# A change to a kernel

A Trainium2 kernel in Tile. Each change is traced through the code before it is run; then its result is given, and at the end why.

## The inputs

From the reference program:

~~~python
D_MODEL = 2048
BATCH = 1
SEQ = 256
DEPTH = 1
DEC_BATCH = 8
DEC_SEQ = 1
PAST_LEN = 2048
PAGE_SIZE = 128
D_MIX = D_MODEL
D_A = D_MIX // 2
D_B = D_MIX - D_A
H_A = 4
DK = D_A // H_A
DV = D_A // H_A
G_B = 8
CONV_W = 3
D_FF = 5504
CHUNK = 64
GATE_CAP = 15.0
EPS = 1e-6
D_IN_TOT = 4 * D_A + 2 * H_A + 3 * D_B
kernel_name = "hymba_mlstm_shortconv_macaron_step"
_drawn_inputs = setup_inputs
def setup_inputs(seed: int = 0) -> dict:
    key = jax.random.key(seed)
    ks = iter(jax.random.split(key, 32))
    f32 = jnp.float32
    def nrm(shape, scale):
        return jax.random.normal(next(ks), shape, f32) * scale
    def gain(shape):
        return 1.0 + nrm(shape, 0.05)
    b_in = jax.random.normal(next(ks), (DEPTH, H_A), f32) * 0.1
    b_fg = 3.0 + jax.random.normal(next(ks), (DEPTH, H_A), f32) * 0.1
    return {
        "x_prompt": nrm((BATCH, SEQ, D_MODEL), 1.0),
        "x_sample": nrm((DEC_BATCH, DEC_SEQ, D_MODEL), 1.0),
        "state_mlstm_C": nrm((DEPTH, DEC_BATCH, H_A, DK, DV), 0.1),
        "state_mlstm_n": nrm((DEPTH, DEC_BATCH, H_A, DK), 0.1),
        "state_mlstm_m": nrm((DEPTH, DEC_BATCH, H_A), 1.0),
        "state_conv": nrm((DEPTH, DEC_BATCH, CONV_W - 1, D_B), 1.0),
        "norm_ffn1": gain((DEPTH, D_MODEL)),
        "ffn1_gate": nrm((DEPTH, D_MODEL, D_FF), D_MODEL ** -0.5),
        "ffn1_up": nrm((DEPTH, D_MODEL, D_FF), D_MODEL ** -0.5),
        "ffn1_down": nrm((DEPTH, D_FF, D_MODEL), D_FF ** -0.5),
        "norm_mix": gain((DEPTH, D_MODEL)),
        "w_in": nrm((DEPTH, D_MODEL, D_IN_TOT), D_MODEL ** -0.5),
        "b_gates": jnp.concatenate([b_in, b_fg], axis=-1),
        "conv_w": nrm((DEPTH, CONV_W, D_B), CONV_W ** -0.5),
        "conv_b": nrm((DEPTH, D_B), 0.02),
        "norm_mlstm": gain((DEPTH, D_A)),
        "norm_conv": gain((DEPTH, D_B)),
        "w_out": nrm((DEPTH, D_MIX, D_MODEL), D_MIX ** -0.5),
        "norm_ffn2": gain((DEPTH, D_MODEL)),
        "ffn2_gate": nrm((DEPTH, D_MODEL, D_FF), D_MODEL ** -0.5),
        "ffn2_up": nrm((DEPTH, D_MODEL, D_FF), D_MODEL ** -0.5),
        "ffn2_down": nrm((DEPTH, D_FF, D_MODEL), D_FF ** -0.5),
        "norm_final": gain((D_MODEL,)),
    }
def setup_inputs(seed=0):
    import zlib
    import numpy as np
    out = dict(_drawn_inputs(seed))
    spreads = {}
    factors = {'conv_b': 4.82, 'norm_mlstm': 3.775, 'norm_ffn2': 3.65}
    for name, (base, spread) in spreads.items():
        noise = np.random.default_rng([zlib.crc32(name.encode()), seed]).standard_normal(out[name].shape)
        drawn = base * np.exp(spread * noise) if base else spread * noise
        out[name] = __import__('jax').numpy.asarray(drawn.astype(out[name].dtype))
    for name, factor in factors.items():
        out[name] = (out[name] * factor).astype(out[name].dtype)
    return out
~~~

## The kernel

This version passes the check below. Parts that the changes do not touch are left out, as marked.

~~~python
from contextlib import ExitStack
import concourse.bass as bass
import concourse.tile as tile
from concourse import mybir
from concourse.masks import make_identity
from concourse._compat import with_exitstack
F32 = mybir.dt.float32
F32R = mybir.dt.float32r
F16 = mybir.dt.float16
AF = mybir.ActivationFunctionType
ALU = mybir.AluOpType
D = 2048
KB = D // 128
SEQ = 256
NS = 8
T = SEQ + NS
DFF = 5504
NFB = DFF // 128
HALVES = (range(0, 22), range(22, NFB))
DA = 1024
NH = 4
HD = 256
EPS = 1e-6
CAP = 15.0
WK = 8
WARM = 8
SW, SX, S3 = 2.0**14, 2.0**8, 2.0**8
SA = {"1": 2.0**9, "2": 2.0**7}
SEEN = 16
SUMS = (2.0**20, 2.0**60)
SQUARES = (2.0, 2.0**29)
NSTAT = 320
FIRST = [(0, 1), (1, 1)] + [(k, 2) for k in range(2, KB, 2)]
V_N1, V_MIX, V_N2, V_FIN = 0, 16, 32, 48
V_ML, V_NC, V_CB, V_CW = 64, 72, 80, 88
NV = 112
Q, K, V, O, GB, GC, XC = (8 * i for i in range(7))
def head_blocks(hd):
    return [p + 2 * hd + i for p in (Q, K, V) for i in range(2)]
def conv_blocks(cb):
    return [GC + cb, XC + cb, GB + cb]
MIX_ORDER = "h0 c0 c1 h1 c2 c3 h2 c4 c5 h3 c6 c7 o0 o1 o2 o3 o4 o5 o6 o7".split()
def mix_blocks(item):
    n = int(item[1])
    return {"h": head_blocks, "c": conv_blocks, "o": lambda ob: [O + ob]}[item[0]](n)
def weight_plan(a):
    plan = []
    def add(key, src, n, m=128):
        parts = -(-n // WK)
        cut = [n * i // parts for i in range(parts + 1)]
        for k0, k1 in zip(cut, cut[1:]):
            plan.append((key, src[:, k0:k1, :], k1 - k0, m, False))
    def ffn(layer, first):
        gu, d = a[f"w{layer}gu"], a[f"w{layer}d"]
        for half, blocks in enumerate(HALVES):
            for j in blocks:
                if j >= first:
                    add((layer, "g", j), gu[j, 0], KB)
                    add((layer, "u", j), gu[j, 1], KB)
            for db in range(KB):
                b0, b1 = blocks[0], blocks[-1] + 1
                add((layer, "d", half, db), d[db][:, b0:b1, :], b1 - b0)
    four = a["w1gu"][0:2].rearrange("j g p k m -> p (j g) k m")
    for k0, n in FIRST:
        plan.append(("four", four[:, :, k0 : k0 + n, :], 4 * n, 128, True))
    ffn("1", 2)
    add("gates", a["wg"], KB, 64)
    for item in MIX_ORDER:
        for b in mix_blocks(item):
            add(("in", b), a["win"][b], KB)
    for db in range(KB):
        add(("out", db), a["wout"][db], KB)
    ffn("2", 0)
    return plan
def hymba_step(tc: tile.TileContext, a: dict):
    with tc.tile_pool(name="verdict", bufs=1) as pool:
        bad = pool.tile([1, 1], mybir.dt.int32, name="bad")
        step(tc, a, bad)
        again = tc.nc.values_load(bad, min_val=0, max_val=1)
    with tc.If(again > 0):
        step(tc, a)
@with_exitstack
def step(ctx: ExitStack, tc: tile.TileContext, a: dict, bad=None):
    nc = tc.nc
    PSUM = bass.MemoryType.PSUM
    half_size = bad is not None
    PART = F16 if half_size else F32R
    sw, sx, s3 = (SW, SX, S3) if half_size else (1.0, 1.0, 1.0)
    sa = SA if half_size else {"1": 1.0, "2": 1.0}
    AHEAD = 5 if half_size else 3
    const = ctx.enter_context(tc.tile_pool(name="const", bufs=1))
    hpool = ctx.enter_context(tc.tile_pool(name="hpool", bufs=1))
    xpool = ctx.enter_context(tc.tile_pool(name="xpool", bufs=1))
    wpool = ctx.enter_context(tc.tile_pool(name="wpool", bufs=3))
    tmp = ctx.enter_context(tc.tile_pool(name="tmp", bufs=2))
    psum = ctx.enter_context(tc.tile_pool(name="psum", bufs=4, space=PSUM))
    vecs = const.tile([128, NV], F32, name="vecs")
    h = []
    hpair = []
    for kb in range(0, KB, 2):
        t = hpool.tile([128, 2, T], F32, name=f"h{kb}", tag=f"h{kb}")
        hpair.append(t)
        h += [t[:, 0, :], t[:, 1, :]]
    bg = const.tile([64, 1], F32, name="bg")
    nc.gpsimd.dma_start(bg, a["bg"])
    ctx.enter_context(tc.manual_schedule())
    nc.scalar.dma_start(h[0], a["xt"][:, 0, :])
    nc.scalar.dma_start(vecs, a["vecs"])
    ones = const.tile([128, 128], F32, name="ones")
    nc.vector.memset(ones, 1.0)
    warm = const.tile([128, 1], F32, name="warm")
    nc.vector.memset(warm, 0.0)
    nc.scalar.copy(warm, warm)
    for _ in range(WARM):
        idle = psum.tile([128, 512], F32, tag="ps", name="idle", bufs=8)
        nc.tensor.matmul(idle[:, :128], ones, ones, start=True, stop=True)
    zeros = const.tile([128, SEQ], F32, name="zeros")
    nc.vector.memset(zeros, 0.0)
    rs, eps = {}, {}
    for n, g in ((D, 1.0 / (sw * sx)), (D, 1.0), (HD, 1.0), (128, 1.0)):
        rs[n, g] = s = (g / (2.0 * n)) ** (1.0 / 3.0)
        eps[n, g] = const.tile([128, 1], F32, name=f"eps{n}_{g}")
        nc.vector.memset(eps[n, g], EPS / (s * s))
    gains = vecs
    if half_size:
        gains = const.tile([128, V_FIN], F32, name="gains")
        nc.vector.tensor_scalar_mul(gains, vecs[:, :V_FIN], sx)
    ident = const.tile([128, 128], F32, name="ident")
    make_identity(nc, ident)
    plan = weight_plan(a)
    ready = []
    def high(dst, src, scale=1.0):
        if half_size or not isinstance(scale, float):
            nc.scalar.activation(dst, src, AF.Copy, scale=scale)
        else:
            nc.scalar.copy(dst, src)
    def low(dst, src, hi, scale=1.0):
        hi = hi if half_size else hi.bitcast(F32)
        if half_size or not isinstance(scale, float):
            nc.vector.scalar_tensor_tensor(
                dst, src, scale, hi, op0=ALU.mult, op1=ALU.subtract
            )
        else:
            nc.vector.tensor_tensor(dst, src, hi, op=ALU.subtract)
    def fetch():
        if not plan:
            return
        key, src, n, m, four = plan.pop(0)
        raw = wpool.tile([128, WK, 128], F32, tag="wraw", name="wraw", bufs=AHEAD + 1)[:, :n, :m]
        dst = raw.rearrange("p (f k) m -> p f k m", f=4) if four else raw
        nc.sync.dma_start(dst, src)
        hi = wpool.tile([128, WK, 128], PART, tag="whi", name="whi", bufs=AHEAD + 1)
        high(hi[:, :n, :m], raw, sw)
        lo = wpool.tile([128, WK, 128], PART, tag="wlo", name="wlo", bufs=AHEAD + 1)
        low(lo[:, :n, :m], raw, hi[:, :n, :m], sw)
        ready.append((key, hi, lo, n))
    seq, agenda = [0], {}
    def at(delta, fn, *args):
        agenda.setdefault(int(seq[0]) + delta, []).append((fn, args))
    def tick(step=None):
        if step is None:
            seq[0] = int(seq[0]) + 1
        else:
            seq[0] += step
        for fn, args in agenda.pop(seq[0], []):
            fn(*args)
    def bank():
        return psum.tile([128, 512], F32, tag="ps", name="ps", bufs=8)
    def three(ps, wh, wl, xk, first, last):
        nc.tensor.matmul(ps, wh, xk[:, 0, :], start=first, stop=False)
        nc.tensor.matmul(ps, wh, xk[:, 1, :], start=False, stop=False)
        nc.tensor.matmul(ps, wl, xk[:, 0, :], start=False, stop=last)
    def product(key, x, order, m=128):
# ... lines 174 to 176 left out
        while k < len(order):
            while plan and len(ready) < AHEAD:
                fetch()
            got, hi, lo, n = ready.pop(0)
# ... lines 181 to 210 left out
    def t264(tag, bufs=2, p=128):
        return tmp.tile([p, T], F32, tag=tag, name=tag, bufs=bufs)
    def split(dst, src, scale):
        high(dst[:, 0, :], src, scale)
        low(dst[:, 1, :], src, dst[:, 0, :], scale)
    stat = squares = None
    stats, norms, verdicts = [], [], []
    if half_size:
        stat = const.tile([128, NSTAT], F32, name="stat")
        nc.gpsimd.memset(stat, 2.0 * SUMS[0])
        squares = const.tile([128, 8], F32, name="squares")
    def watch(ps, rows=None):
        if half_size:
            j = len(stats)
            stats.append(j)
            for r in rows or [slice(0, 128)]:
                nc.vector.tensor_reduce(
                    stat[r, j : j + 1], ps[r, T - SEEN : T], axis=mybir.AxisListType.X,
                    op=ALU.add, apply_absolute_value=True,
                )
    def watch_norm(ssum):
        if half_size:
            j = 2 * len(norms)
            norms.append(j)
            for i, op in enumerate((ALU.min, ALU.add)):
                nc.vector.tensor_reduce(
                    squares[:, j + i : j + i + 1], ssum, axis=mybir.AxisListType.X, op=op
                )
    def judge(x, bounds):
        n = x.shape[-1]
        ok = tmp.tile([128, NSTAT], F32, tag="ok", name="ok", bufs=1)[:, :n]
        nc.vector.tensor_scalar(ok, x, bounds[0], None, op0=ALU.is_ge)
        nc.vector.scalar_tensor_tensor(
            ok, x, bounds[1], ok, op0=ALU.is_le, op1=ALU.mult
        )
        all_ok = const.tile([128, 1], F32, name=f"verdict{len(verdicts)}")
        nc.vector.tensor_reduce(all_ok, ok, axis=mybir.AxisListType.X, op=ALU.min)
        verdicts.append(all_ok)
    def rsqrt(out, ssum, n, g=1.0, later=False):
        s = rs[n, g]
        y = t264("rs_y", 1)
        w = ssum.shape[-1]
        nc.scalar.activation(
            y[:, :w], ssum, AF.Abs_reciprocal_sqrt, bias=eps[n, g], scale=1.0 / (n * s * s)
        )
        def newton():
            q = t264("rs_q", 1)
            nc.vector.scalar_tensor_tensor(
                q[:, :w], y[:, :w], -1.0, y[:, :w], op0=ALU.mult, op1=ALU.mult
            )
            nc.vector.scalar_tensor_tensor(
                q[:, :w], ssum, n * EPS, q[:, :w], op0=ALU.add, op1=ALU.mult
            )
            nc.vector.scalar_tensor_tensor(
                out, q[:, :w], 3.0 * n * s * s, y[:, :w], op0=ALU.add, op1=ALU.mult
            )
        if later:
            return newton
        newton()
    def column_sums(*src):
        ps = bank()[:, : src[0].shape[-1]]
        for i, s in enumerate(src):
            nc.tensor.matmul(ps, ones, s, start=(i == 0), stop=(i == len(src) - 1))
        return ps
    class Norm:
        def __init__(self, tag, col):
            self.tag, self.col, self.x, self.acc = tag, col, [None] * KB, None
        def block(self, kb, by_act=False):
            self.cut(kb)
            self.square(kb, by_act)
        def cut(self, kb):
            x = xpool.tile([128, 2, T], PART, tag=f"x{kb}", name=f"x{self.tag}{kb}")
            split(x, h[kb], gains[:, self.col + kb : self.col + kb + 1])
            self.x[kb] = x
            return x
        def square(self, kb, by_act=False):
            new = self.acc is None
            sq = t264("acc", 1) if new else t264("sq")
            if by_act:
                nc.scalar.activation(sq, h[kb], AF.Square)
            else:
                nc.gpsimd.tensor_tensor(sq, h[kb], h[kb], op=ALU.mult)
            if new:
                self.acc = sq
            else:
                nc.gpsimd.tensor_tensor(self.acc, self.acc, sq, op=ALU.add)
        def finish(self, *rest, last=False):
            self.r = t264("rstd", 1)
            self.ssum = column_sums(self.acc, *rest)
            rsqrt(self.r, self.ssum, D, 1.0 if last else 1.0 / (sw * sx))
            if not last:
                at(2, watch_norm, self.ssum)
    def ffn(layer, norm, done, start=None):
        with tc.tile_pool(name=f"act_{norm.tag}", bufs=1) as apool:
            first = True
            for half, blocks in enumerate(HALVES):
                act = {}
                for i, j in enumerate(blocks):
# ... lines 309 to 328 left out
                    t = apool.tile([128, 2, T], PART, tag=f"a{i}", name=f"a{i}")
# ... lines 330 to 332 left out
                for db in range(KB):
                    ps = product((layer, "d", half, db), act, list(blocks))
                    nc.vector.scalar_tensor_tensor(
                        h[db], ps, 0.5 / (sw * sa[layer]), h[db], op0=ALU.mult, op1=ALU.add
                    )
                    if half == 1:
# ... lines 339 to 341 left out
    def ahead(part):
        k0, n = part
        if k0:
            nc.sync.dma_start(
                hpair[k0 // 2][:, k0 % 2 : k0 % 2 + n, :], a["xt"][:, k0 : k0 + n, :]
            )
        for kb in range(k0, k0 + n):
            n1.block(kb, kb % 2 == 0)
    nm = Norm("m", V_MIX)
    ffn("1", n1, nm.block, lambda: products4(n1.x, ahead))
    n2 = Norm("2", V_N2)
    mix(tc, a, nm, n2, h, dict(
        const=const, tmp=tmp, psum=psum, ident=ident, ones=ones, zeros=zeros, vecs=vecs, bg=bg,
        product=product, split=split, rsqrt=rsqrt, column_sums=column_sums, t264=t264,
        bank=bank, at=at, tick=tick, watch=watch, high=high, low=low, PART=PART, s3=s3,
        out_scale=1.0 / (sw * s3),
    ))
    nf = Norm("f", V_FIN)
    def done(kb):
        gain = vecs[:, V_FIN + kb : V_FIN + kb + 1]
        if kb < KB - 1:
            nf.square(kb)
            nc.scalar.activation(h[kb], h[kb], AF.Copy, scale=gain)
        else:
            sq = t264("sq")
            nc.vector.tensor_tensor(sq, h[kb], h[kb], op=ALU.mult)
            nf.finish(sq, last=True)
            nc.scalar.activation(h[kb], h[kb], AF.Copy, scale=gain)
    early = []
    def judge_early():
        early.append(len(stats))
        judge(stat[:, : early[0]], SUMS)
    if half_size:
        at(2 * NFB + 2 * KB - 8, judge_early)
    ffn("2", n2, done)
# ... lines 377 to 382 left out
    if half_size:
        watch_norm(nf.ssum)
        judge(stat[:, early[0] : len(stats)], SUMS)
        judge(squares, SQUARES)
        ps = bank()[:1, :1]
        for i, v in enumerate(verdicts):
            nc.tensor.matmul(
                ps, v, ones[:, :1], start=(i == 0), stop=(i == len(verdicts) - 1)
            )
        some = const.tile([1, 1], F32, name="some")
        nc.vector.tensor_scalar(some, ps, 128.0 * len(verdicts) - 0.5, None, op0=ALU.is_lt)
        nc.vector.tensor_copy(bad, some)
def mix(tc, a, nm, n2, h, e):
# ... lines 396 to 398 left out
    ident, bg = e["ident"], e["bg"]
    product, split, rsqrt, column_sums, t264 = (
        e["product"], e["split"], e["rsqrt"], e["column_sums"], e["t264"])
    bank, at, tick = e["bank"], e["at"], e["tick"]
    watch, high, low, PART = e["watch"], e["high"], e["low"], e["PART"]
    all_k = range(KB)
    def project(b, out=None, tag="ta"):
        ps = product(("in", b), nm.x, all_k)
        z = out if out is not None else t264(tag)
        nc.vector.tensor_tensor(z, ps, nm.r, op=ALU.mult)
        watch(ps)
        return z
    outer = ExitStack()
    keep = outer.enter_context(tc.tile_pool(name="keep", bufs=1))
    x3 = [None] * 16
    for cb in range(8):
        x3[8 + cb] = keep.tile([128, 2, T], PART, tag=f"yb{cb}", name=f"yb{cb}")
    ha = [keep.tile([128, 2, T], F32, tag=f"ha{i}", name=f"ha{i}") for i in range(NH)]
    inner = ExitStack()
    mp = inner.enter_context(tc.tile_pool(name="mixp", bufs=1))
    psg = product("gates", nm.x, all_k, m=64)
    nm.finish()
    zg = t264("ta", p=64)
    nc.vector.tensor_tensor(zg, psg, nm.r[:64], op=ALU.mult)
    watch(psg, [slice(0, 4), slice(32, 36)])
    bg15 = const.tile([64, 1], F32, name="bg15")
    nc.vector.tensor_scalar_mul(bg15, bg, 1.0 / CAP)
    gl = mp.tile([64, T], F32, name="gl")
    la, lb, lc = (t264(tag, p=64) for tag in ("tb", "tc", "yc"))
    f = slice(32, 64)
    rows = mp.tile([8, 2 * HD + 2], F32, tag="r", name="rows")
    rows = rows[:4, : 2 * SEQ].rearrange("p (j t) -> p j t", j=2)
    drows = tc.dram_tile([4, 2, SEQ], F32, name="drows")
    icol = mp.tile([128, 2, 4], F32, name="icol")
    sm = mp.tile([8, 6, 4], F32, name="sm")
    mi, ms, si, wi, em, rd = (sm[:, i, :] for i in range(6))
    m0 = mp.tile([8, 4], F32, name="m0")
    nc.gpsimd.dma_start(m0, a["m0"])
    buf = mp.tile([128, 8, NS, 2], F32, name="buf")
    nc.gpsimd.dma_start(buf, a["conv0"])
    cvp = mp.tile([128, 8, 2], F32, name="cvp")
    cvs = mp.tile([128, 8, NS, 2], F32, name="cvs")
    def gates_cap():
        nc.scalar.activation(zg, zg, AF.Tanh, bias=bg15, scale=1.0 / CAP)
        nc.vector.tensor_scalar_mul(gl, zg, CAP)
        nc.scalar.activation(la[f], gl[f], AF.Abs)
        nc.scalar.activation(la[f], la[f], AF.Exp, scale=-1.0)
    def gates_log():
        nc.vector.tensor_scalar_add(lb[f], la[f], 2.0)
        nc.vector.reciprocal(lb[f], lb[f])
        nc.vector.tensor_tensor(la[f], la[f], lb[f], op=ALU.mult)
        nc.vector.tensor_tensor(lb[f], la[f], la[f], op=ALU.mult)
        nc.vector.tensor_scalar_mul(lc[f], lb[f], 1.0 / 15.0)
    def gates_series():
        for n in (13, 11, 9, 7, 5, 3):
            nc.vector.scalar_tensor_tensor(
                lc[f], lc[f], 1.0 / n, lb[f], op0=ALU.add, op1=ALU.mult
            )
    def gates_rows():
        nc.vector.scalar_tensor_tensor(lc[f], lc[f], 1.0, la[f], op0=ALU.add, op1=ALU.mult)
        nc.vector.tensor_scalar_min(lb[f], gl[f], 0.0)
        nc.vector.scalar_tensor_tensor(gl[f], lc[f], -2.0, lb[f], op0=ALU.mult, op1=ALU.add)
        nc.vector.tensor_copy(rows[:, 0, :], gl[32:36, :SEQ])
        nc.vector.tensor_tensor_scan(
            rows[:, 1, :], rows[:, 0, :], gl[0:4, :SEQ], 0.0, op0=ALU.add, op1=ALU.max
        )
        nc.gpsimd.dma_start(drows, rows)
        nc.gpsimd.dma_start(a["m_p"], rows[:, 1, SEQ - 1 : SEQ])
    def gates_by_token():
        pst = bank()
        for sb in range(2):
# ... lines 470 to 476 left out
        gs = mp.tile([8, 64], F32, name="gs")
        nc.vector.tensor_copy(gs, pst[:8, 128:192])
        nc.vector.tensor_tensor(mi, gs[:, 32:36], m0, op=ALU.add)
        nc.vector.tensor_tensor(ms, mi, gs[:, 0:4], op=ALU.max)
        nc.vector.tensor_tensor(si, mi, ms, op=ALU.subtract)
        nc.vector.tensor_tensor(wi, gs[:, 0:4], ms, op=ALU.subtract)
        nc.scalar.activation(sm[:, 2:4, :], sm[:, 2:4, :], AF.Exp)
        nc.scalar.activation(em, ms, AF.Exp, scale=-1.0)
        nc.gpsimd.dma_start(a["m_s"], ms)
    for n, fn in enumerate((gates_cap, gates_log, gates_series, gates_rows, gates_by_token)):
        at(n + 1, fn)
    class Head:
        def __init__(self, hd):
            self.hd = hd
            self.n = mp.tile([8, HD], F32, tag="n", name="n")
            nc.gpsimd.dma_start(self.n, a["n0"][:, hd])
            at(4, self.load_decays)
            at(5, self.mask_log_f)
# ... lines 495 to 498 left out
            for n, b in enumerate(head_blocks(hd)):
                t = mp.tile([128, T], F32, tag=f"qkv{n}", name="qkv", bufs=2)
# ... lines 501 to 505 left out
            at(2.5, self.weigh)
            at(3, self.by_token)
            at(3.5, self.keys_values)
            at(4.5, self.outputs)
            at(5, self.size)
            at(5.5, self.invert)
            at(6, self.divide)
            at(6.5, self.state)
            at(7, self.keep_state)
            self.rb, self.c = [], []
            for n in range(4):
                at(1.5 + n if n < 3 else 6, self.sample_state, n)
                at(2.5 + n if n < 3 else 6, self.sample_rows, n)
                at(3.5 + 1.5 * n, self.sample_update, n)
                at(5 + 1.5 * n, self.sample_output, n)
            at(10, self.squares)
            at(11.5, self.norm)
            at(12, self.scale)
        def load_decays(self):
            self.bc = mp.tile([128, 2, SEQ], F32, tag="bc", name="bc", bufs=1)
            nc.gpsimd.dma_start(self.bc, drows[self.hd].partition_broadcast(128))
        def mask_log_f(self):
            self.ex = []
            for sb in range(2):
                w = SEQ - 128 * sb
                x = mp.tile([128, w], F32, tag=f"ex{sb}", name="ex", bufs=2)
                nc.gpsimd.affine_select(
                    x, self.bc[:, 0, 128 * sb :], pattern=[[1, w]], compare_op=ALU.is_gt,
                    fill=0.0, base=0, channel_multiplier=-1,
                )
                self.ex.append(x)
        def decays(self):
            for sb, x in enumerate(self.ex):
                w = SEQ - 128 * sb
                nc.vector.tensor_tensor_scan(
                    x, x, zeros[:, :w], icol[:, sb, self.hd : self.hd + 1],
                    op0=ALU.add, op1=ALU.add,
                )
                nc.vector.tensor_tensor(x, x, self.bc[:, 1, 128 * sb :], op=ALU.subtract)
        def decays_exp(self):
            for x in self.ex:
                nc.scalar.activation(x, x, AF.Exp)
            self.emb = mp.tile([128, SEQ], F32, tag="emb", name="emb", bufs=2)
            nc.scalar.activation(self.emb, self.bc[:, 1, :], AF.Exp, scale=-1.0)
        def mask_decays(self):
            for sb, x in enumerate(self.ex):
                nc.gpsimd.affine_select(
                    x, x, pattern=[[1, SEQ - 128 * sb]], compare_op=ALU.is_ge,
                    fill=0.0, base=0, channel_multiplier=-1,
                )
        def scores(self):
            self.ps = ps = bank()
            for sb in range(2):
                w = SEQ - 128 * sb
                for i in range(2):
                    nc.tensor.matmul(
                        ps[:, 256 * sb : 256 * sb + w],
                        self.k[i][:, 128 * sb : 128 * sb + 128], self.q[i][:, 128 * sb : SEQ],
                        start=(i == 0), stop=(i == 1),
                    )
        def weigh(self):
            self.p = []
            for sb in range(2):
                w = SEQ - 128 * sb
                t = mp.tile([128, w], F32, tag=f"p{sb}", name="p")
                nc.vector.scalar_tensor_tensor(
                    t, self.ps[:, 256 * sb : 256 * sb + w], 1.0 / 16.0, self.ex[sb],
                    op0=ALU.mult, op1=ALU.mult,
                )
                self.p.append(t)
        def by_token(self):
            self.pk, self.pv = pk, pv = bank(), bank()
            for sb in range(2):
                for i in range(2):
                    c = slice(256 * sb + 128 * i, 256 * sb + 128 * i + 128)
                    s = slice(128 * sb, 128 * sb + 128)
                    nc.tensor.transpose(pk[:, c], self.k[i][:, s], ident)
                    nc.tensor.transpose(pv[:, c], self.v[i][:, s], ident)
        def keys_values(self):
            pk, pv = self.pk, self.pv
            self.vt = vt = mp.tile([128, 2, HD + 1], F32, tag="vt", name="vt")
            nc.gpsimd.memset(vt[:, :, HD : HD + 1], 1.0)
            self.kt = kt = mp.tile([128, 2, HD], F32, tag="kt", name="kt")
            for sb in range(2):
                w = SEQ - 128 * sb
                nc.vector.tensor_scalar(
                    kt[:, sb, :], pk[:, 256 * sb : 256 * sb + 256],
                    self.ex[sb][:, w - 1 : w], 1.0 / 16.0, op0=ALU.mult, op1=ALU.mult,
                )
            nc.scalar.copy(vt[:, :, :HD], pv.rearrange("p (s c) -> p s c", s=2))
        def outputs(self):
            self.pn, self.pd = pn, pd = bank(), bank()
            for sb in range(2):
                nc.tensor.matmul(
                    pd[:, 128 * sb : 256], ones, self.p[sb], start=(sb == 0), stop=(sb == 1)
                )
            for eb in range(2):
                for sb in range(2):
                    nc.tensor.matmul(
                        pn[:, 256 * eb + 128 * sb : 256 * eb + 256],
                        self.vt[:, sb, 128 * eb : 128 * eb + 128], self.p[sb],
                        start=(sb == 0), stop=(sb == 1),
                    )
        def size(self):
            self.den = mp.tile([128, SEQ], F32, tag="den", name="den")
            nc.scalar.activation(self.den, self.pd[:, :SEQ], AF.Abs)
        def invert(self):
            nc.vector.tensor_tensor(self.den, self.den, self.emb, op=ALU.max)
            nc.vector.reciprocal(self.den, self.den)
        def divide(self):
            for eb in range(2):
                nc.vector.tensor_tensor(
                    ha[self.hd][:, eb, :SEQ], self.pn[:, 256 * eb : 256 * eb + 256], self.den,
                    op=ALU.mult,
                )
        def state(self):
            self.pc = []
            for db in range(2):
                pc = bank()
                self.pc.append(pc)
                for sb in range(2):
                    nc.tensor.matmul(
                        pc[:, : HD + 1], self.kt[:, sb, 128 * db : 128 * db + 128],
                        self.vt[:, sb, :], start=(sb == 0), stop=(sb == 1),
                    )
        def keep_state(self):
            co = mp.tile([128, 2, HD + 1], F32, tag="co", name="co")
            for db, pc in enumerate(self.pc):
                nc.scalar.copy(co[:, db, :], pc[:, : HD + 1])
            nc.gpsimd.dma_start(a["c_p"][:, self.hd], co)
        def samples(self):
            self.pq = pq = bank()
            for i in range(2):
                nc.tensor.transpose(
                    pq[:8, 128 * i : 128 * i + 128], self.q[i][:, SEQ:T], ident
                )
                nc.tensor.transpose(
                    pq[:8, 256 + 128 * i : 384 + 128 * i], self.k[i][:, SEQ:T], ident
                )
        def sample_vectors(self):
            hd, pq = self.hd, self.pq
            self.vs = vs = mp.tile([128, 2, NS], F32, tag="vs", name="vs", bufs=2)
            for i in range(2):
                nc.gpsimd.tensor_copy(vs[:, i, :], self.v[i][:, SEQ:T])
            r = mp.tile([8, 2 * HD + 2], F32, tag="r", name="r")
            nc.vector.tensor_copy(r[:, :HD], pq[:8, :HD])
            nc.vector.tensor_scalar(
                r[:, HD : 2 * HD], pq[:8, HD : 2 * HD], wi[:, hd : hd + 1], 1.0 / 16.0,
                op0=ALU.mult, op1=ALU.mult,
            )
            nn = self.n
            nc.vector.scalar_tensor_tensor(
                nn, nn, si[:, hd : hd + 1], r[:, HD : 2 * HD], op0=ALU.mult, op1=ALU.add
            )
            junk = mp.tile([128, HD], F32, tag="jk", name="jk")[:8]
            rdh = rd[:, hd : hd + 1]
            nc.vector.scalar_tensor_tensor(
                junk, nn, 1.0, r[:, :HD], op0=ALU.mult, op1=ALU.mult, accum_out=rdh
            )
            nc.vector.tensor_scalar(mi[:, hd : hd + 1], rdh, -1.0, None, op0=ALU.mult)
            nc.vector.tensor_tensor(rdh, rdh, mi[:, hd : hd + 1], op=ALU.max)
            nc.vector.tensor_tensor(rdh, rdh, em[:, hd : hd + 1], op=ALU.max)
            nc.vector.reciprocal(r[:, 2 * HD + 1 : 2 * HD + 2], rdh)
            nc.vector.tensor_copy(r[:, 2 * HD : 2 * HD + 1], si[:, hd : hd + 1])
            self.dr = tc.dram_tile([8, 2 * HD + 2], F32, name=f"dr{hd}")
            nc.gpsimd.dma_start(self.dr, r)
            nc.gpsimd.dma_start(a["n_s"][:, hd], nn)
        def sample_state(self, n):
            c = mp.tile([128, 2, 2, HD], F32, tag="cs", name="cs", bufs=3)
            nc.gpsimd.dma_start(
                c, a["c0"][2 * n : 2 * n + 2, self.hd].rearrange("b p e d -> p b e d")
            )
            self.c.append(c)
        def sample_rows(self, n):
            rb = mp.tile([128, 2, 2 * HD + 2], F32, tag="rb", name="rb", bufs=3)
            nc.gpsimd.dma_start(rb, self.dr[2 * n : 2 * n + 2].partition_broadcast(128))
            self.rb.append(rb)
        def sample_update(self, n):
            rb, c = self.rb[n], self.c[n]
            for b in range(2):
                wk = rb[:, b, HD : 2 * HD]
                vk = mp.tile([128, HD], F32, tag="vk", name="vk", bufs=2)
                for eb, out in enumerate((vk, wk)):
                    nc.scalar.activation(
                        out, wk, AF.Copy, scale=self.vs[:, eb, 2 * n + b : 2 * n + b + 1]
                    )
                nc.scalar.activation(
                    c[:, b], c[:, b], AF.Copy, scale=rb[:, b, 2 * HD : 2 * HD + 1]
                )
                for eb, add in enumerate((vk, wk)):
                    nc.gpsimd.tensor_tensor(c[:, b, eb], c[:, b, eb], add, op=ALU.add)
        def sample_output(self, n):
            rb, c = self.rb[n], self.c[n]
            nc.gpsimd.dma_start(
                a["c_s"][2 * n : 2 * n + 2, self.hd].rearrange("b p e d -> p b e d"), c
            )
            num = mp.tile([128, 2, 2], F32, tag="num", name="num", bufs=2)
            jk = mp.tile([128, HD], F32, tag="jk", name="jk", bufs=1)
            for b in range(2):
                for eb in range(2):
                    nc.vector.scalar_tensor_tensor(
                        jk, c[:, b, eb, :], 1.0, rb[:, b, :HD], op0=ALU.mult, op1=ALU.mult,
                        accum_out=num[:, eb, b : b + 1],
                    )
            for eb in range(2):
                nc.vector.tensor_tensor(
                    ha[self.hd][:, eb, SEQ + 2 * n : SEQ + 2 * n + 2], num[:, eb, :],
                    rb[:, :, 2 * HD + 1], op=ALU.mult,
                )
        def squares(self):
            x = ha[self.hd]
            self.sq, sq1 = t264("rs"), t264("rs_q", 1)
            for i, t in enumerate((self.sq, sq1)):
                nc.gpsimd.tensor_tensor(t, x[:, i, :], x[:, i, :], op=ALU.mult)
            nc.gpsimd.tensor_tensor(self.sq, self.sq, sq1, op=ALU.add)
        def norm(self):
            self.rs = t264("rs")
            self.newton = rsqrt(self.rs, column_sums(self.sq), HD, later=True)
        def scale(self):
            self.newton()
            x, rs = ha[self.hd], self.rs
            for i in range(2):
                nc.vector.tensor_tensor(x[:, i, :], x[:, i, :], rs, op=ALU.mult)
    class Conv:
        def __init__(self, cb):
            self.cb = cb
            self.zc = project(GC + cb, tag="ta")
            self.zx = project(XC + cb, tag="tb")
            at(1, self.inputs)
            at(1.5, self.first_tap)
            at(2, self.other_taps)
            at(3, self.gated)
            at(3.5, self.square)
            at(4.5, self.sums)
            at(5, self.scale)
            at(5.5, self.high)
            at(6, self.low)
            self.zb = project(GB + cb, tag="tc")
        def inputs(self):
            cb, zc, zx = self.cb, self.zc, self.zx
            self.u = u = mp.tile([128, SEQ + 2 + 3 * NS], F32, tag="u", name="u", bufs=2)
            us = u[:, SEQ + 2 :].rearrange("p (b j) -> p b j", j=3)
            nc.gpsimd.memset(u[:, 0:2], 0.0)
            nc.vector.tensor_tensor(u[:, 2 : SEQ + 2], zc[:, :SEQ], zx[:, :SEQ], op=ALU.mult)
            nc.gpsimd.tensor_copy(us[:, :, 0:2], buf[:, cb])
            nc.vector.tensor_tensor(us[:, :, 2], zc[:, SEQ:], zx[:, SEQ:], op=ALU.mult)
            nc.gpsimd.tensor_copy(cvp[:, cb, :], u[:, SEQ : SEQ + 2])
            nc.gpsimd.tensor_copy(cvs[:, cb], us[:, :, 1:3])
            self.y = y = t264("yc")
            self.taps = (
                (y[:, :SEQ], lambda j: u[:, j : j + SEQ]),
                (y[:, SEQ:], lambda j: us[:, :, j]),
            )
        def col(self, j):
            return vecs[:, V_CW + 8 * j + self.cb : V_CW + 8 * j + self.cb + 1]
        def first_tap(self):
            bias = vecs[:, V_CB + self.cb : V_CB + self.cb + 1]
            for dst, tap in self.taps:
                nc.scalar.activation(dst, tap(0), AF.Identity, bias=bias, scale=self.col(0))
        def other_taps(self):
            for dst, tap in self.taps:
                for j in (1, 2):
                    nc.vector.scalar_tensor_tensor(
                        dst, tap(j), self.col(j), dst, op0=ALU.mult, op1=ALU.add
                    )
        def gated(self):
            y = self.y
            nc.vector.tensor_tensor(y, y, self.zb, op=ALU.mult)
        def square(self):
            self.sq = t264("sq")
            nc.scalar.activation(self.sq, self.y, AF.Square)
        def sums(self):
            self.rs = t264("rs")
            self.newton = rsqrt(self.rs, column_sums(self.sq), 128, later=True)
        def scale(self):
            self.newton()
            col = vecs[:, V_NC + self.cb : V_NC + self.cb + 1]
            nc.vector.scalar_tensor_tensor(
                self.y, self.y, col, self.rs, op0=ALU.mult, op1=ALU.mult
            )
        def high(self):
            high(x3[8 + self.cb][:, 0, :], self.y, e["s3"])
        def low(self):
            t = x3[8 + self.cb]
            low(t[:, 1, :], self.y, t[:, 0, :], e["s3"])
    def gate(ob):
        zo = project(O + ob, tag="ta")
        so = t264("tb")
        nc.scalar.activation(so, zo, AF.Sigmoid)
        t = ha[ob // 2][:, ob % 2, :]
        nc.vector.scalar_tensor_tensor(
            t, t, vecs[:, V_ML + ob : V_ML + ob + 1], so, op0=ALU.mult, op1=ALU.mult
        )
    last = len(MIX_ORDER) - 2
    for item in MIX_ORDER[:last]:
        {"h": Head, "c": Conv, "o": gate}[item[0]](int(item[1]))
    nc.gpsimd.dma_start(a["conv_p"], cvp)
    nc.gpsimd.dma_start(a["conv_s"], cvs)
    inner.close()
    with tc.tile_pool(name="x3a", bufs=1, reuse_waits="tile") as x3p:
        def cut(ob):
            x3[ob] = x3p.tile([128, 2, T], PART, tag=f"xa{ob}", name=f"xa{ob}")
            split(x3[ob], ha[ob // 2][:, ob % 2, :], e["s3"])
        tail = [int(item[1]) for item in MIX_ORDER[last:]]
        for ob in range(8):
            if ob not in tail:
# ... lines 812 to 816 left out
        for db in range(KB):
            ps = product(("out", db), x3, order)
            nc.vector.scalar_tensor_tensor(
                h[db], ps, e["out_scale"], h[db], op0=ALU.mult, op1=ALU.add
            )
            n2.block(db)
            watch(ps)
    outer.close()
def _f(x):
    import numpy as np
    return np.ascontiguousarray(x)
def _blocks(w, cols=128):
    k, n = w.shape
    return _f(w.reshape(k // 128, 128, n // cols, cols).transpose(2, 1, 0, 3))
def _cols(v):
    return v.reshape(-1, 128).T
def kernel(**inputs):
# ... lines 834 to 837 left out
    arrays = {}
    x = np.concatenate([i["x_prompt"].reshape(SEQ, D), i["x_sample"].reshape(NS, D)], 0)
    arrays["xt"] = _f(x.T.reshape(KB, 128, T).transpose(1, 0, 2))
    for n in "12":
# ... lines 842 to 860 left out
    arrays["c0"] = _f(
        i["state_mlstm_C"][0].reshape(NS, NH, HD, 2, 128).transpose(0, 1, 4, 3, 2))
    arrays["n0"] = _f(i["state_mlstm_n"][0])
    arrays["m0"] = _f(i["state_mlstm_m"][0])
    arrays["conv0"] = _f(i["state_conv"][0].reshape(NS, 2, 8, 128).transpose(3, 2, 0, 1))
    outs = {
        "yt": (128, KB, T), "c_p": (128, NH, 2, HD + 1), "m_p": (NH, 1), "conv_p": (128, 8, 2),
        "c_s": (NS, NH, 128, 2, HD), "n_s": (NS, NH, HD), "m_s": (NS, NH),
        "conv_s": (128, 8, NS, 2),
    }
    nc = bacc.Bacc("TRN2", target_bir_lowering=False, num_devices=1)
    feed, aps = {}, {}
    for name, arr in arrays.items():
        feed[f"in_{name}"] = arr
        aps[name] = nc.dram_tensor(f"in_{name}", arr.shape, F32, kind="ExternalInput").ap()
    for name, shape in outs.items():
        aps[name] = nc.dram_tensor(f"out_{name}", shape, F32, kind="ExternalOutput").ap()
# ... lines 878 to 882 left out
    cp = o["c_p"].transpose(1, 2, 0, 3).reshape(NH, HD, HD + 1)
    cs = o["c_s"].transpose(0, 1, 4, 3, 2).reshape(NS, NH, HD, HD)
    return (
        _f(y[:SEQ].reshape(1, SEQ, D)),
        _f(y[SEQ:].reshape(NS, 1, D)),
        _f(cp[None, None, :, :, :HD]),
        _f(cp[None, None, :, :, HD]),
        _f(o["m_p"].reshape(1, 1, NH)),
        _f(o["conv_p"].transpose(2, 1, 0).reshape(1, 1, 2, DA)),
        _f(cs[None]),
        _f(o["n_s"][None]),
        _f(o["m_s"][None]),
        _f(o["conv_s"].transpose(2, 3, 1, 0).reshape(1, NS, 2, DA)),
    )
~~~

## The check

Each version is built for the chip and then run in the instruction-level simulator with its race detector on. The run must end, and the outputs must be finite and agree with the reference within bounds. A version can fail by a data race, a semaphore race, a deadlock, NaN or inf, wrong values, a read of memory that it has not written, or a refusal by the build. The simulator fills memory that was never written with NaN and refuses most reads of bytes that still belong to an earlier tile. Tile gives a tile its slot at its first write; tiles of one tag take their slots in the order in which the code first writes them, while other ready work may be reordered; a deadlock over slots is found when the kernel is built.

## Change 1, to the kernel above

~~~diff
--- before.py
+++ after.py
@@ -87,7 +87,7 @@
     PART = F16 if half_size else F32R
     sw, sx, s3 = (SW, SX, S3) if half_size else (1.0, 1.0, 1.0)
     sa = SA if half_size else {"1": 1.0, "2": 1.0}
-    AHEAD = 5 if half_size else 3
+    AHEAD = 5 if half_size else 2
     const = ctx.enter_context(tc.tile_pool(name="const", bufs=1))
     hpool = ctx.enter_context(tc.tile_pool(name="hpool", bufs=1))
     xpool = ctx.enter_context(tc.tile_pool(name="xpool", bufs=1))
@@ -436,8 +436,10 @@
     nc.gpsimd.dma_start(m0, a["m0"])
     buf = mp.tile([128, 8, NS, 2], F32, name="buf")
     nc.gpsimd.dma_start(buf, a["conv0"])
-    cvp = mp.tile([128, 8, 2], F32, name="cvp")
-    cvs = mp.tile([128, 8, NS, 2], F32, name="cvs")
+    ua = mp.tile([128, 8, SEQ + 2 + 3 * NS], F32, name="ua")
+    uas = ua[:, :, SEQ + 2 :].rearrange("p c (b j) -> p c b j", j=3)
+    nc.gpsimd.memset(ua[:, :, 0:2], 0.0)
+    at(2, lambda: nc.gpsimd.tensor_copy(uas[:, :, :, 0:2], buf))
     def gates_cap():
         nc.scalar.activation(zg, zg, AF.Tanh, bias=bg15, scale=1.0 / CAP)
         nc.vector.tensor_scalar_mul(gl, zg, CAP)
@@ -512,13 +514,16 @@
             at(6, self.divide)
             at(6.5, self.state)
             at(7, self.keep_state)
-            self.rb, self.c = [], []
+            self.rb, self.c, self.jk = [], [], {}
             for n in range(4):
-                at(1.5 + n if n < 3 else 6, self.sample_state, n)
-                at(2.5 + n if n < 3 else 6, self.sample_rows, n)
-                at(3.5 + 1.5 * n, self.sample_update, n)
-                at(5 + 1.5 * n, self.sample_output, n)
-            at(10, self.squares)
+                at(1.5 + n if n < 3 else 6.5, self.sample_state, n)
+                at(2.5 + n if n < 3 else 6.5, self.sample_rows, n)
+                at(3.5 + 1.5 * n, self.sample_decay, n)
+                at(4 + 1.5 * n, self.sample_update, n)
+                at(5 + 1.5 * n, self.sample_terms, n)
+                at(5.5 + 1.5 * n, self.sample_output, n)
+            at(10.5, self.squares)
+            at(11, self.add_squares)
             at(11.5, self.norm)
             at(12, self.scale)
         def load_decays(self):
@@ -548,9 +553,9 @@
             self.emb = mp.tile([128, SEQ], F32, tag="emb", name="emb", bufs=2)
             nc.scalar.activation(self.emb, self.bc[:, 1, :], AF.Exp, scale=-1.0)
         def mask_decays(self):
-            for sb, x in enumerate(self.ex):
+            for x in self.ex:
                 nc.gpsimd.affine_select(
-                    x, x, pattern=[[1, SEQ - 128 * sb]], compare_op=ALU.is_ge,
+                    x[:, :128], x[:, :128], pattern=[[1, 128]], compare_op=ALU.is_ge,
                     fill=0.0, base=0, channel_multiplier=-1,
                 )
         def scores(self):
@@ -644,9 +649,6 @@
                 )
         def sample_vectors(self):
             hd, pq = self.hd, self.pq
-            self.vs = vs = mp.tile([128, 2, NS], F32, tag="vs", name="vs", bufs=2)
-            for i in range(2):
-                nc.gpsimd.tensor_copy(vs[:, i, :], self.v[i][:, SEQ:T])
             r = mp.tile([8, 2 * HD + 2], F32, tag="r", name="r")
             nc.vector.tensor_copy(r[:, :HD], pq[:8, :HD])
             nc.vector.tensor_scalar(
@@ -657,7 +659,7 @@
             nc.vector.scalar_tensor_tensor(
                 nn, nn, si[:, hd : hd + 1], r[:, HD : 2 * HD], op0=ALU.mult, op1=ALU.add
             )
-            junk = mp.tile([128, HD], F32, tag="jk", name="jk")[:8]
+            junk = mp.tile([8, HD], F32, tag="jk8", name="jk8")
             rdh = rd[:, hd : hd + 1]
             nc.vector.scalar_tensor_tensor(
                 junk, nn, 1.0, r[:, :HD], op0=ALU.mult, op1=ALU.mult, accum_out=rdh
@@ -665,7 +667,8 @@
             nc.vector.tensor_scalar(mi[:, hd : hd + 1], rdh, -1.0, None, op0=ALU.mult)
             nc.vector.tensor_tensor(rdh, rdh, mi[:, hd : hd + 1], op=ALU.max)
             nc.vector.tensor_tensor(rdh, rdh, em[:, hd : hd + 1], op=ALU.max)
-            nc.vector.reciprocal(r[:, 2 * HD + 1 : 2 * HD + 2], rdh)
+            nc.vector.reciprocal(rdh, rdh)
+            nc.vector.tensor_scalar(r[:, :HD], r[:, :HD], rdh, None, op0=ALU.mult)
             nc.vector.tensor_copy(r[:, 2 * HD : 2 * HD + 1], si[:, hd : hd + 1])
             self.dr = tc.dram_tile([8, 2 * HD + 2], F32, name=f"dr{hd}")
             nc.gpsimd.dma_start(self.dr, r)
@@ -680,44 +683,46 @@
             rb = mp.tile([128, 2, 2 * HD + 2], F32, tag="rb", name="rb", bufs=3)
             nc.gpsimd.dma_start(rb, self.dr[2 * n : 2 * n + 2].partition_broadcast(128))
             self.rb.append(rb)
+        def sample_decay(self, n):
+            rb, c = self.rb[n], self.c[n]
+            for b in range(2):
+                nc.scalar.activation(
+                    c[:, b], c[:, b], AF.Copy, scale=rb[:, b, 2 * HD : 2 * HD + 1]
+                )
         def sample_update(self, n):
             rb, c = self.rb[n], self.c[n]
             for b in range(2):
-                wk = rb[:, b, HD : 2 * HD]
-                vk = mp.tile([128, HD], F32, tag="vk", name="vk", bufs=2)
-                for eb, out in enumerate((vk, wk)):
-                    nc.scalar.activation(
-                        out, wk, AF.Copy, scale=self.vs[:, eb, 2 * n + b : 2 * n + b + 1]
+                col = SEQ + 2 * n + b
+                for eb in range(2):
+                    nc.vector.scalar_tensor_tensor(
+                        c[:, b, eb], rb[:, b, HD : 2 * HD], self.v[eb][:, col : col + 1],
+                        c[:, b, eb], op0=ALU.mult, op1=ALU.add,
                     )
-                nc.scalar.activation(
-                    c[:, b], c[:, b], AF.Copy, scale=rb[:, b, 2 * HD : 2 * HD + 1]
-                )
-                for eb, add in enumerate((vk, wk)):
-                    nc.gpsimd.tensor_tensor(c[:, b, eb], c[:, b, eb], add, op=ALU.add)
-        def sample_output(self, n):
+        def sample_terms(self, n):
             rb, c = self.rb[n], self.c[n]
             nc.gpsimd.dma_start(
                 a["c_s"][2 * n : 2 * n + 2, self.hd].rearrange("b p e d -> p b e d"), c
             )
-            num = mp.tile([128, 2, 2], F32, tag="num", name="num", bufs=2)
-            jk = mp.tile([128, HD], F32, tag="jk", name="jk", bufs=1)
+            self.jk[n] = jk = mp.tile([128, 2, 2, HD], F32, tag="jk", name="jk", bufs=2)
+            nc.vector.tensor_tensor(
+                jk, c, rb[:, :, :HD].unsqueeze(2).to_broadcast([128, 2, 2, HD]), op=ALU.mult
+            )
+        def sample_output(self, n):
             for b in range(2):
+                col = SEQ + 2 * n + b
                 for eb in range(2):
-                    nc.vector.scalar_tensor_tensor(
-                        jk, c[:, b, eb, :], 1.0, rb[:, b, :HD], op0=ALU.mult, op1=ALU.mult,
-                        accum_out=num[:, eb, b : b + 1],
+                    nc.scalar.activation(
+                        self.jk[n][:, b, eb], self.jk[n][:, b, eb], AF.Copy,
+                        accum_out=ha[self.hd][:, eb, col : col + 1],
                     )
-            for eb in range(2):
-                nc.vector.tensor_tensor(
-                    ha[self.hd][:, eb, SEQ + 2 * n : SEQ + 2 * n + 2], num[:, eb, :],
-                    rb[:, :, 2 * HD + 1], op=ALU.mult,
-                )
         def squares(self):
-            x = ha[self.hd]
-            self.sq, sq1 = t264("rs"), t264("rs_q", 1)
-            for i, t in enumerate((self.sq, sq1)):
-                nc.gpsimd.tensor_tensor(t, x[:, i, :], x[:, i, :], op=ALU.mult)
-            nc.gpsimd.tensor_tensor(self.sq, self.sq, sq1, op=ALU.add)
+            self.sq2 = mp.tile([128, 2, T], F32, tag="sq2", name="sq2")
+            nc.scalar.activation(self.sq2, ha[self.hd], AF.Square)
+        def add_squares(self):
+            self.sq = t264("rs")
+            nc.vector.tensor_tensor(
+                self.sq, self.sq2[:, 0, :], self.sq2[:, 1, :], op=ALU.add
+            )
         def norm(self):
             self.rs = t264("rs")
             self.newton = rsqrt(self.rs, column_sums(self.sq), HD, later=True)
@@ -736,21 +741,16 @@
             at(2, self.other_taps)
             at(3, self.gated)
             at(3.5, self.square)
-            at(4.5, self.sums)
-            at(5, self.scale)
-            at(5.5, self.high)
-            at(6, self.low)
+            at(5, self.sums)
+            at(5.5, self.scale)
+            at(6, self.high)
+            at(6.5, self.low)
             self.zb = project(GB + cb, tag="tc")
         def inputs(self):
             cb, zc, zx = self.cb, self.zc, self.zx
-            self.u = u = mp.tile([128, SEQ + 2 + 3 * NS], F32, tag="u", name="u", bufs=2)
-            us = u[:, SEQ + 2 :].rearrange("p (b j) -> p b j", j=3)
-            nc.gpsimd.memset(u[:, 0:2], 0.0)
+            u, us = ua[:, cb], uas[:, cb]
             nc.vector.tensor_tensor(u[:, 2 : SEQ + 2], zc[:, :SEQ], zx[:, :SEQ], op=ALU.mult)
-            nc.gpsimd.tensor_copy(us[:, :, 0:2], buf[:, cb])
             nc.vector.tensor_tensor(us[:, :, 2], zc[:, SEQ:], zx[:, SEQ:], op=ALU.mult)
-            nc.gpsimd.tensor_copy(cvp[:, cb, :], u[:, SEQ : SEQ + 2])
-            nc.gpsimd.tensor_copy(cvs[:, cb], us[:, :, 1:3])
             self.y = y = t264("yc")
             self.taps = (
                 (y[:, :SEQ], lambda j: u[:, j : j + SEQ]),
@@ -799,6 +799,10 @@
     last = len(MIX_ORDER) - 2
     for item in MIX_ORDER[:last]:
         {"h": Head, "c": Conv, "o": gate}[item[0]](int(item[1]))
+    cvp = mp.tile([128, 8, 2], F32, name="cvp")
+    nc.scalar.copy(cvp, ua[:, :, SEQ : SEQ + 2])
+    cvs = mp.tile([128, 8, NS, 2], F32, name="cvs")
+    nc.scalar.copy(cvs, uas[:, :, :, 1:3])
     nc.gpsimd.dma_start(a["conv_p"], cvp)
     nc.gpsimd.dma_start(a["conv_s"], cvs)
     inner.close()
~~~

### Trace

1. Hunks in order.
- `AHEAD` in the fallback goes from 3 to 2, so `wraw`, `whi` and `wlo` have 3 slots each.
- `ua` [128, 8, 282] replaces the per-block `u`. Its pad is memset and its sample history is copied once. `cvp` and `cvs` move to the end.
- The head agenda is retimed, with new `sample_decay`, `sample_terms` and `add_squares`.
- `mask_decays` covers 128 columns only.
- `sample_vectors` drops `vs`, takes tag `jk8`, inverts `rdh` in place and scales `r[:, :HD]`.
- The sample update moves to VectorE. `jk` becomes [128, 2, 2, HD] with 2 slots, and the sum is a ScalarE `accum_out`.
- Squares go to a new tile `sq2`.
- The `Conv` late steps shift by 0.5, and its inputs use `ua` slices.

2. `AHEAD` = 2. Can three slots starve? `while plan and len(ready) < AHEAD: fetch()` leaves at most 2 pieces ready, and one is popped for the matmuls. That makes 3 live pieces for 3 slots. The loop bodies of `product` and `products4` are partly left out, but the same relation (AHEAD + 1) held at 3 + 1.

3. Space, fallback during `mix`, in bytes per partition, padded to 32.
- const: 448+32+512+32+1024+128+512+32 = 2720. `bad` is 32.
- hpool 8·2112 = 16896. xpool 16·2112 = 33792. wpool 3·3·4096 = 36864.
- tmp: printed tags `acc` 1, `sq` 2, `rstd` 1, `rs_y` 1, `rs_q` 1, `ta`/`tb`/`tc`/`yc` 8, `rs` 2, so 16·1056 = 16896.
- keep: 12·2112 = 25344.
- mixp: `gl` 1056, `r` 2080, `icol`/`sm`/`m0` 160, `buf` 512, `ua` 9024, `cvp`/`cvs` 576, `gs` 256, `n` 1024, `qkv` 12672, `bc` 2048, `ex` 3072, `emb` 2048, `p` 1536, `vt` 2080, `kt` 2048, `den` 1024, `co` 2080, `jk8` 1024, `cs` 12288, `rb` 12384, `jk` 8192, `sq2` 2112, in all 79296.
The sum is 211840. The Trainium skill's SBUF page gives about 208 KiB usable, which is 212992. The printed tiles fit with about 1,000 bytes over; unseen tmp tags in `ffn` could use that up, and nothing printed shows one.

4. `ua`. Who writes each column before the taps read it? Columns 0:2 come from `nc.gpsimd.memset(ua[:, :, 0:2], 0.0)`. Columns 2:258 and every third sample column come from the two products in `inputs`. The other sample columns come from `tensor_copy(uas[:, :, :, 0:2], buf)`, traced at +2 from the gates product. The first `Conv` follows head 0's six projections, so that copy is traced earlier. Every column of slice `cb` is filled by `at(1)`, and `first_tap` runs at 1.5. For `cvp`, token 254 sits at column 256 and token 255 at 257, which is `ua[:, :, SEQ : SEQ + 2]`. The final copies follow c7's `inputs` by more than five products. All these operands are SBUF with at most three free dimensions.

5. `mask_decays`. Does skipping columns 128 and up for sb = 0 lose a zero? The condition is column − partition ≥ 0. At column 128 and partition 127 it gives 1, so nothing there was ever cleared. For sb = 1 the width is 128 anyway.

6. Agenda per n, relative to the end of the head's projections:
- n=0: state 1.5, rows 2.5, decay 3.5, update 4, terms 5, output 5.5.
- n=1: 2.5, 3.5, 5, 5.5, 6.5, 7.
- n=2: 3.5, 4.5, 6.5, 7, 8, 8.5.
- n=3: 6.5, 6.5, 8, 8.5, 9.5, 10.
All times are multiples of 0.5, as before. c[3] and rb[3] reuse the slots of c[0] and rb[0], last used by terms at 5, before 6.5. jk[2] at 8 follows jk[0]'s last use at 5.5, and jk[3] at 9.5 follows jk[1]'s at 7. With 12 products between heads, the next head's first state load comes at 13.5. `squares` at 10.5 follows the last output at 10.

7. Update values. Was: vk = wk·v[0], wk = wk·v[1], added to decayed c. Now `c = rb[k]·v[eb][:, col] + c`, with col = SEQ + 2n + b: n=0 gives 256 and 257, n=3 gives 262 and 263. `rb` is no longer overwritten, and the decay precedes the update. `self.v[eb]` has two slots per tag, and the head after next is the first to reuse them. The scalar is an fp32 [128, 1] pointer in SBUF, legal for VectorE.

8. Output. `jk` = c · q broadcast over eb, then each [128, 256] run is summed by a ScalarE Copy with an accumulator into `ha`. The scaling by 1/den must now come from q itself: `tensor_scalar(r[:, :HD], r[:, :HD], rdh, ...)` divides q after `junk` has used the raw q. The numerics agree with the old product by `rb[:, :, 2 * HD + 1]`.

9. That moves the only consumer of column 513. Who writes `r`, of shape `[8, 2 * HD + 2]` = [8, 514]?
- columns 0:256: `nc.vector.tensor_copy(r[:, :HD], pq[:8, :HD])`, then the scaling;
- columns 256:512: the `wi` product;
- column 512: `nc.vector.tensor_copy(r[:, 2 * HD : 2 * HD + 1], si[...])`;
- column 513: formerly `reciprocal(r[:, 2 * HD + 1 : 2 * HD + 2], rdh)`, now `reciprocal(rdh, rdh)`, which does not touch `r`.
The tile keeps width 514, the dram tile keeps `[8, 2 * HD + 2]`, and `nc.gpsimd.dma_start(self.dr, r)` reads the whole of it.

10. Could an earlier tile have filled column 513 legitimately? The tag `r` has one slot. Its earlier tenant `rows` is cut to `rows[:4, : 2 * SEQ]`, columns 0:512, so it never reaches 513, and rows 4 to 7 were not written by it. In any case those bytes would belong to another tile. The new `r` leaves 8 words per head unwritten, first for head 0. Memory under `mixp` either was never written or was left by earlier pools such as `act_1`; both cases make the DMA's source illegitimate.

11. Does it matter that nobody uses the value? `sample_rows` copies all 514 columns into `rb`, and later readers take 0:256, 256:512 and 512:513. Outputs would be unaffected, so wrong values are not the symptom. The offending access is the DMA read itself, before any later reader.

12. Remaining places. `sq2` is written whole by one ScalarE Square of `ha`, whose prompt columns come from `divide` and sample columns from the four outputs. For tag `rs`, c1 uses it until 10.5; the head takes slots at 11 and 11.5, each free by then. `Conv` `low` at 6.5 ends c7 at 11.5 of head 3's count, within the 12 products before `inner.close()`. `jk8` is written whole by the `scalar_tensor_tensor`.

13. Weighing. The space sum is tight, but the printed tiles fit. The timing, slots and arithmetic close. The one fault on every schedule is column 513 of `r`, read by `dma_start(self.dr, r)` in head 0 without any writer. The forecast is a refused read of unwritten or foreign bytes; the remaining doubt is whether the simulator tolerates a DMA of bytes that nobody uses.

Verdict before the run: it reads memory that it has not written, or goes out of bounds (chance of passing: 9 in 100).

### Result

The version read memory that it had not written, or went out of bounds.

~~~text
RuntimeError: Attempt to read data for sbuf tensor r_9467 (id: 1173) accessed memory that's potentially conflicting with
  - a18_7162 (line 329, id: 877)
~~~

## Trying a fix

Steps 9 to 11 found this: `r_9467` (id 1173) is the tile `r`, and `a18_7162` (line 329, id 877) is the earlier owner of unwritten column 513. The repair drops that dead column from `r`, `self.dr` and `rb`, rather than filling it.

~~~diff
--- before.py
+++ after.py
@@ -650,5 +650,5 @@
         def sample_vectors(self):
             hd, pq = self.hd, self.pq
-            r = mp.tile([8, 2 * HD + 2], F32, tag="r", name="r")
+            r = mp.tile([8, 2 * HD + 1], F32, tag="r", name="r")
             nc.vector.tensor_copy(r[:, :HD], pq[:8, :HD])
             nc.vector.tensor_scalar(
@@ -671,5 +671,5 @@
             nc.vector.tensor_scalar(r[:, :HD], r[:, :HD], rdh, None, op0=ALU.mult)
             nc.vector.tensor_copy(r[:, 2 * HD : 2 * HD + 1], si[:, hd : hd + 1])
-            self.dr = tc.dram_tile([8, 2 * HD + 2], F32, name=f"dr{hd}")
+            self.dr = tc.dram_tile([8, 2 * HD + 1], F32, name=f"dr{hd}")
             nc.gpsimd.dma_start(self.dr, r)
             nc.gpsimd.dma_start(a["n_s"][:, hd], nn)
@@ -681,5 +681,5 @@
             self.c.append(c)
         def sample_rows(self, n):
-            rb = mp.tile([128, 2, 2 * HD + 2], F32, tag="rb", name="rb", bufs=3)
+            rb = mp.tile([128, 2, 2 * HD + 1], F32, tag="rb", name="rb", bufs=3)
             nc.gpsimd.dma_start(rb, self.dr[2 * n : 2 * n + 2].partition_broadcast(128))
             self.rb.append(rb)
~~~

All 513 columns of `r` now have a writer before the DMA, and both transfers keep equal shapes. The last column read is 512, so no reader loses its data. No tile grows, and an fp32 row of 513 elements stays aligned to its element size. What remains is a second fault behind the stopped run, in the retimed sample updates, the accumulated sums or the fallback; the trace found none, so a pass is likely. Chance of passing: 86 in 100.

The patched version passed the check.

The run confirms that the refused read is gone with the three widths at `2 * HD + 1`, and it showed no second fault; nothing was run on a chip. The patch cures the fault by removing the dead column, adds no order and keeps all of the change. `rows` under the same tag still has `2 * HD + 2` columns, which is harmless, since only 0:512 is used; narrowing it would be tidier.

## Why change 1 failed

The rule comes from the check: every word of an SBUF tile that a DMA reads needs a writer under that tile, whether or not anyone uses it later. In the original kernel the same DMA was protected by `nc.vector.reciprocal(r[:, 2 * HD + 1 : 2 * HD + 2], rdh)`. By the code a chip would not be harmed, since the stale word reaches no result (not run).

The trace in hindsight. The forecast before the run was right, and steps 9 to 11 decided it. Step 3 slips twice, without effect. It counts 32 bytes for `bad` in the fallback, but the `verdict` pool is closed before `with tc.If(again > 0)`. It also counts 128 bytes for four `eps` tiles, but in the fallback `1.0 / (sw * sx)` is 1.0, so the first two have the same name and share one slot of `const`. Without these two its items come to 211776, which is about 1,000 under the usable space of about 212,800.

The message settles step 10's alternative: the bytes were left by an earlier tile. It also settles step 13's doubt: a DMA of bytes that nobody uses is still refused. Step 3's doubt over unseen tmp tags closes as well, since the build reached the simulator. Step 2 rested on the left-out parts of `product` and `products4`, and step 10's pool name `act_1` on an unprinted tag. The pass of the patched version bears out that the timing, slots and arithmetic close, as step 13 held; for the fallback it shows that it builds, and the printed result does not tell whether `again` was set and the fallback ran.

To carry over. When a change drops or redirects the write of one column of a tile that a DMA sends whole, recount the written columns against the tile's declared width. Narrow the tile and its copies where a column has lost both its writer and its reader.
